# A change to a kernel

A Trainium2 kernel in Tile. Each change is traced through the code before it is run; then its result is given, and at the end why.

## The inputs

From the reference program:

~~~python
D_MODEL = 1024
BATCH = 1
SEQ = 1024
DEPTH = 2
N_EVEN = (DEPTH + 1) // 2
N_ODD = DEPTH // 2
EPS = 1e-6
CONF_WIDTH = D_MODEL // 2
CONF_KERNEL = 31
LRU_WIDTH = D_MODEL // 2
LRU_HEADS = 8
LRU_HEAD_DIM = LRU_WIDTH // LRU_HEADS
LRU_CONV = 4
LRU_C = 8.0
AB_IN = 2 * CONF_WIDTH + 2 * LRU_WIDTH
AB_OUT = CONF_WIDTH + LRU_WIDTH
ML_HEADS = 8
ML_V_DIM = D_MODEL
ML_HEAD_V = ML_V_DIM // ML_HEADS
ML_HEAD_QK = ML_HEAD_V // 2
ML_QK_DIM = ML_HEADS * ML_HEAD_QK
ML_CHUNK = 64
ML_IN = 2 * ML_QK_DIM + 2 * ML_V_DIM + 2 * ML_HEADS
D_FF = int(math.ceil(8 * D_MODEL / 3 / 256)) * 256
kernel_name = 'hybrid_conformer_rglru_mlstm_block'
_drawn_inputs = setup_inputs
def setup_inputs(seed: int = 0) -> dict:
    key = jax.random.key(seed)
    ks = iter(jax.random.split(key, 40))
    def nrm(shape, scale):
        return jax.random.normal(next(ks), shape, jnp.float32) * scale
    def gain(shape):
        return 1.0 + nrm(shape, 0.05)
    lam_u = jax.random.uniform(next(ks), (N_EVEN, LRU_WIDTH), jnp.float32, minval=0.9, maxval=0.999)
    lam_base = lam_u ** (1.0 / LRU_C)
    lru_lambda = jnp.log(lam_base) - jnp.log1p(-lam_base)
    ml_b_in = nrm((N_ODD, ML_IN), 0.02)
    f_bias = jnp.linspace(3.0, 6.0, ML_HEADS, dtype=jnp.float32) + nrm((N_ODD, ML_HEADS), 0.1)
    ml_b_in = ml_b_in.at[:, ML_IN - ML_HEADS:].set(f_bias)
    return {
        'x': nrm((BATCH, SEQ, D_MODEL), 1.0),
        'pre_mix_g': gain((DEPTH, D_MODEL)),
        'post_mix_g': gain((DEPTH, D_MODEL)),
        'pre_ffn_g': gain((DEPTH, D_MODEL)),
        'post_ffn_g': gain((DEPTH, D_MODEL)),
        'ab_w_in': nrm((N_EVEN, D_MODEL, AB_IN), D_MODEL ** -0.5),
        'ab_b_in': nrm((N_EVEN, AB_IN), 0.02),
        'conf_conv_w': nrm((N_EVEN, CONF_KERNEL, CONF_WIDTH), CONF_KERNEL ** -0.5),
        'conf_conv_b': nrm((N_EVEN, CONF_WIDTH), 0.02),
        'conf_ln_g': gain((N_EVEN, CONF_WIDTH)),
        'conf_ln_b': nrm((N_EVEN, CONF_WIDTH), 0.02),
        'lru_conv_w': nrm((N_EVEN, LRU_CONV, LRU_WIDTH), LRU_CONV ** -0.5),
        'lru_conv_b': nrm((N_EVEN, LRU_WIDTH), 0.02),
        'lru_w_a': nrm((N_EVEN, LRU_HEADS, LRU_HEAD_DIM, LRU_HEAD_DIM), LRU_HEAD_DIM ** -0.5),
        'lru_b_a': nrm((N_EVEN, LRU_HEADS, LRU_HEAD_DIM), 0.02),
        'lru_w_x': nrm((N_EVEN, LRU_HEADS, LRU_HEAD_DIM, LRU_HEAD_DIM), LRU_HEAD_DIM ** -0.5),
        'lru_b_x': nrm((N_EVEN, LRU_HEADS, LRU_HEAD_DIM), 0.02),
        'lru_lambda': lru_lambda,
        'ab_w_out': nrm((N_EVEN, AB_OUT, D_MODEL), AB_OUT ** -0.5),
        'ml_w_in': nrm((N_ODD, D_MODEL, ML_IN), D_MODEL ** -0.5),
        'ml_b_in': ml_b_in,
        'ml_head_g': gain((N_ODD, ML_V_DIM)),
        'ml_w_out': nrm((N_ODD, ML_V_DIM, D_MODEL), ML_V_DIM ** -0.5),
        'ffn_w_gate': nrm((DEPTH, D_MODEL, D_FF), D_MODEL ** -0.5),
        'ffn_w_up': nrm((DEPTH, D_MODEL, D_FF), D_MODEL ** -0.5),
        'ffn_w_down': nrm((DEPTH, D_FF, D_MODEL), D_FF ** -0.5),
    }
def setup_inputs(seed=0):
    import zlib
    import numpy as np
    out = dict(_drawn_inputs(seed))
    spreads = {}
    factors = {'lru_b_a': 8.0, 'lru_b_x': 8.0}
    for name, (base, spread) in spreads.items():
        noise = np.random.default_rng([zlib.crc32(name.encode()), seed]).standard_normal(out[name].shape)
        drawn = base * np.exp(spread * noise) if base else spread * noise
        out[name] = __import__('jax').numpy.asarray(drawn.astype(out[name].dtype))
    for name, factor in factors.items():
        out[name] = (out[name] * factor).astype(out[name].dtype)
    return out
~~~

## The kernel

This version passes the check below. Parts that the changes do not touch are left out, as marked.

~~~python
from contextlib import ExitStack
import concourse.bass as bass
import concourse.tile as tile
from concourse import mybir
from concourse.masks import make_identity
from concourse._compat import with_exitstack
F32 = mybir.dt.float32
F32R = mybir.dt.float32r
BF16 = mybir.dt.bfloat16
AF = mybir.ActivationFunctionType
OP = mybir.AluOpType
P = 128
D = 1024
S = 1024
T = 512
NT = 4
KB = 8
EPS = 1e-6
NFF = 22
# ... lines 20 to 30 stand in the diff
                  ("rconv_w", 4 * RK), ("rconv_b", 4), ("b_a", 4), ("b_x", 4), ("lam", 4),
# ... lines 32 to 36 left out
def trunk(ctx: ExitStack, tc: tile.TileContext, x, w_in, w_out, w_gate, w_up, w_down,
          m_in, m_v, m_g, m_out, lru_w, vecs, post_mix, post_ffn, v_bias, out):
    nc = tc.nc
    cp = ctx.enter_context(tc.tile_pool(name="cp", bufs=1))
    wp = ctx.enter_context(tc.tile_pool(name="wp", bufs=4))
    up = ctx.enter_context(tc.tile_pool(name="up", bufs=1))
# ... lines 43 to 50 stand in the diff
        return up.tile(shape, F32, tag="s", name=name, bufs=NS)
    def ps_main(name):
        return pp.tile([P, T], F32, tag="mm", name=name, bufs=4)
    def ps_aux(shape, name):
        return pp.tile(shape, F32, tag="aux", name=name, bufs=4)
    vec = cp.tile([P, NV], F32, tag="vec", name="vec")
    def V(name, i=0, n=1):
        o = VEC[name][0] + i
        return vec[:, o:o + n]
    ident = cp.tile([P, P], F32, tag="ident", name="ident")
# ... lines 61 to 67 left out
    nc.gpsimd.affine_select(out=mask, in_=mask, pattern=[[1, P]], compare_op=OP.is_ge, fill=NEG,
# ... lines 69 to 74 stand in the diff
            self.done = []
            self.used = 0
# ... lines 77 to 87 stand in the diff
        def get(self, n, ahead=2):
            r = []
            for _ in range(n):
                while len(self.done) < min(self.used + 1 + ahead, len(self.src)):
                    self.prep()
                r.append(self.done[self.used])
                self.done[self.used] = None
# ... lines 95 to 104 stand in the diff
    def rstat(src, name, vector=False, junk=None):
        ss = sp.tile([P, 1], F32, tag="ss", name=f"ss{name}", bufs=4)
        if junk is None:
            junk = sp.tile([P, D], BF16, tag="junk", name=f"junk{name}", bufs=1)
        if vector:
            nc.vector.scalar_tensor_tensor(junk, src, 1.0, src, op0=OP.mult, op1=OP.mult,
                                           accum_out=ss)
# ... lines 112 to 118 left out
    def row(src, name):
        t = sp.tile([P, D + 16], F32, tag="row", name=name, bufs=1)
        n = src.shape[-1]
        nc.sync.dma_start(t[:, 0:n], src.partition_broadcast(P))
        return t[:, 0:n]
# ... lines 124 to 128 left out
        xn = unit([P, D], F32, f"xn{name}")
# ... lines 130 to 135 left out
    def to_feature(xn, g, res, name):
        for k in range(KB):
            ps = ps_aux([P, T], f"pt{name}{k}")
            for t in range(NT):
                nc.tensor.transpose(ps[:, t * P:(t + 1) * P], xn[t][:, k * P:(k + 1) * P], ident)
            u = unit([P, 2, T], F32R, f"xT{name}{k}")
            gk = V(*g(k))
            nc.scalar.activation(u[:, 0], ps, AF.Identity, scale=gk)
            nc.vector.scalar_tensor_tensor(u[:, 1], ps, gk, u[:, 0].bitcast(F32), op0=OP.mult,
                                           op1=OP.subtract)
            res.append(u)
            yield
    def prenorm(xs, g, res, name):
        xn = []
# ... lines 150 to 153 left out
    class Out:
        def __init__(self, name):
            self.name = name
            self.y = None
            self.ready = -1
# ... lines 159 to 165 stand in the diff
        for t in range(NT):
            while o.ready < t:
# ... lines 168 to 174 left out
            nc.vector.scalar_tensor_tensor(xt, y, r, xt, op0=OP.mult, op1=OP.add)
            nc.sync.dma_start(dst[rows], xt)
            yield
            xn.append(scaled(xt, f"n{name}{t}"))
# ... lines 179 to 185 stand in the diff
        for t in range(NT):
            while o.ready < t:
                yield
            y = o.y[t]
            rows = slice((h * NT + t) * P, (h * NT + t + 1) * P)
            xt = load_x(src, h * NT + t, f"xr{name}{t}")
            yg = []
            s2 = sp.tile([P, 2], F32, tag="ss2", name=f"ss2{name}{t}", bufs=2)
            for i in range(2):
                c = slice(i * T, (i + 1) * T)
                junk = sp.tile([P, D], BF16, tag="junk", name=f"junk{name}{t}{i}", bufs=1)
                nc.scalar.activation(junk[:, 0:T], y[:, c], AF.Square, scale=1.0 / 32.0,
                                     accum_out=s2[:, i:i + 1])
# ... lines 199 to 210 left out
    def in_block(xT, name):
        (w,) = W.get(1)
        ps = ps_main(f"pi{name}")
        for k in range(KB):
            mm3(ps, (w[0][:, k * P:(k + 1) * P], w[1][:, k * P:(k + 1) * P]),
                (xT[k][:, 0], xT[k][:, 1]), k == 0, k == KB - 1)
        return ps
    def accum_out(o, st, b0, b1, first, last, name, by_t=False):
        np_ = (b1 - b0) // 2
        o.alloc()
        by_t = by_t or (last and np_ == 1)
        ws = {}
# ... lines 223 to 226 left out
        for t, dh in order:
# ... lines 228 to 242 left out
    def src_out(a, chunk):
        b0, b1 = chunk
        W.src += [a[dh, p] for dh in range(2) for p in range(b0 // 2, b1 // 2)]
    class Project:
        def __init__(self, yT, o, chunks):
            self.yT = yT
            self.o = o
            self.chunks = chunks
            self.us = {}
        def prep(self, i):
            for b in range(*self.chunks[i]):
                if b not in self.us:
                    u = unit([P, 2, T], F32R, f"ys{self.o.name}{b}")
                    split(u[:, 0], u[:, 1], self.yT[b])
                    self.us[b] = u
        def st(self, b, t):
            u = self.us[b]
            return (u[:, 0, t * P:(t + 1) * P], u[:, 1, t * P:(t + 1) * P])
        def run(self, before_last=None):
            self.prep(0)
            for i, c in enumerate(self.chunks):
                last = i == len(self.chunks) - 1
                if last and before_last is not None:
# ... lines 266 to 291 stand in the diff
    cy = cp.tile([P, 4, CK - 1], F32, tag="cy", name="cy")
    cr = cp.tile([P, 4, RK - 1], F32, tag="cr", name="cr")
    chs = cp.tile([P, 4], F32, tag="chs", name="chs")
    def log1p_exp(dst, e, shape, pool_tag):
# ... lines 296 to 305 left out
        nc.vector.scalar_tensor_tensor(dst, q, 2.0, dst, op0=OP.mult, op1=OP.mult)
    def lru_consts():
# ... lines 308 to 313 left out
        nc.scalar.activation(e, e, AF.Exp, scale=-1.0)
        log1p_exp(p8, e, [P, 4], "lc")
        nc.vector.tensor_scalar(m, lam, -1.0, 0.0, op0=OP.mult, op1=OP.max)
        nc.vector.tensor_tensor(p8, p8, m, op=OP.add)
        nc.vector.tensor_scalar(n8, p8, -8.0, None, op0=OP.mult)
        nc.vector.tensor_scalar(p8, p8, 8.0, None, op0=OP.mult)
    IN0 = [4, 0, 12, 5, 1, 13, 14, 15, 6, 2, 7, 3, 8, 9, 10, 11]
    class Mix0:
        def __init__(self, h):
            self.h = h
            self.rec = {}
            self.pairs = {}
            self.sig = {}
            self.y = {}
            self.gel = {}
            self.yT = {}
    def pair(m, what, j, n):
        if m.h == 0:
            return small([P, n], f"{what}{m.h}{j}")
        if j % 2 == 0:
            m.pairs[what] = unit([P, 2, 516], F32, f"{what}{m.h}{j}")
        return m.pairs[what][:, j % 2, 0:n]
    def in0(m, xT):
        h = m.h
        for b in IN0:
            ps = in_block(xT, f"a{h}_{b}")
            bias = V("ab_b", b)
            if b >= 12:
# ... lines 342 to 347 left out
                nc.scalar.activation(r[:, RK - 1:], ps, AF.Identity, bias=bias)
                if h == 0:
                    nc.vector.tensor_copy(cr[:, j], r[:, T:T + RK - 1])
                m.rec[j] = r
            elif b >= 8:
                g = pair(m, "gel", b - 8, T)
                nc.scalar.activation(g, ps, AF.Gelu_apprx_tanh, bias=bias)
                m.gel[b - 8] = g
            elif b >= 4:
                g = small([P, T], f"sig{h}{b}")
                nc.scalar.activation(g, ps, AF.Sigmoid, bias=bias)
                m.sig[b - 4] = g
            else:
                y = small([P, CK - 1 + T], f"cy{h}{b}")
# ... lines 362 to 381 left out
    def lru(m, j, res):
# ... lines 383 to 399 left out
        nc.scalar.activation(a, r, AF.Exp, scale=n8[:, j:j + 1])
        nc.scalar.activation(tt, r, AF.Tanh, scale=p8[:, j:j + 1])
# ... lines 402 to 404 left out
        nc.vector.scalar_tensor_tensor(tt, r, 1.0, tt, op0=OP.add, op1=OP.mult)
        nc.scalar.activation(tt, tt, AF.Sqrt)
        yield
        nc.vector.tensor_tensor(i, i, tt, op=OP.mult)
        yield
        nc.vector.tensor_tensor_scan(r, a, i, chs[:, j:j + 1] if h else 0.0, op0=OP.mult,
                                     op1=OP.add)
        if h == 0:
            nc.vector.tensor_copy(chs[:, j:j + 1], r[:, T - 1:T])
        yield
        res[j] = r
    def conformer(m):
        h = m.h
        acc = [small([P, T], f"acc{h}{j}") for j in range(4)]
        todo = list(range(4))
        live = []
        while todo or live:
            while todo and len(live) < 2 and todo[0] in m.y:
                j = todo.pop(0)
                live.append(conv(acc[j], m.y.pop(j), "conv_w", j, CK, V("conv_b", j)))
            for g in list(live):
                if next(g, 0) == 0:
                    live.remove(g)
# ... lines 428 to 456 left out
    def lrus(m):
        res = {}
        for j in range(4):
            while j not in m.rec:
                yield
            yield from lru(m, j, res)
        for j in range(4):
            while j not in m.gel:
                yield
            nc.vector.tensor_tensor(res[j], res[j], m.gel.pop(j), op=OP.mult)
            m.yT[4 + j] = res[j]
            yield
    def mixer0(m):
        if m.h == 0:
            lru_consts()
        gens = [lrus(m), conformer(m)]
        while gens:
            for g in list(gens):
                if next(g, 0) == 0:
                    gens.remove(g)
                yield
# ... lines 478 to 483 left out
    nc.gpsimd.memset(mst, 0.0)
    kb8 = cp.tile([P, 4], F32, tag="kb8", name="kb8")
    d_a = [dp.tile([8, T], F32, tag=f"da{h}", name=f"da{h}") for h in range(2)]
    d_o = [dp.tile([8, P, T], F32, tag=f"do{h}", name=f"do{h}") for h in range(2)]
    d_w = [dp.tile([8, T], F32, tag=f"dw{h}", name=f"dw{h}") for h in range(2)]
    class Mix1:
        def __init__(self, h):
            self.h = h
            self.q = [None] * 4
            self.k = [None] * 4
            self.o = 0
            self.v = None
            self.gates = None
            self.yT = None
    VG = ((0, 3, 384), (3, 3, 384), (6, 2, 272))
    def in1(m, xT):
        h = m.h
        v = [unit([P, 8, 129], F32, f"v{h}{t}") for t in range(NT)]
        gi = sp.tile([P, NT, 40], F32, tag="gi", name=f"gi{h}", bufs=1)
        gf = sp.tile([P, NT, 8], F32, tag="gf", name=f"gf{h}", bufs=1)
# ... lines 504 to 507 left out
        for g0, gn, w_ in reversed(VG):
            for c in range(2):
                ws = W.get(2)
                for t in range(NT):
                    ps = ps_main(f"pv{h}{g0}{c}{t}")
# ... lines 513 to 521 left out
                    add = vb[:, g0 * P:g0 * P + n].rearrange("p (a b) -> p a b", b=P)
                    nc.vector.tensor_tensor(d, p3, add if c == 0 else d, op=OP.add)
                    if w_ > n:
                        for j, d in ((0, gi[:, t, 0:8]), (8, gf[:, t])):
                            add = vb[:, D + j:D + j + 8]
                            nc.vector.tensor_tensor(d, ps[:, n + j:n + j + 8],
                                                    add if c == 0 else d, op=OP.add)
                    yield 2.6 * w_ / T
            m.gates = (gi, gf)
        m.v = v
        for b in range(8):
            ps = in_block(xT, f"mq{h}{b}")
            u = small([P, T], f"qk{h}{b}")
            if b < 4:
                nc.scalar.activation(u, ps, AF.Identity, bias=V("ml_b", b))
                m.q[b] = u
            else:
                nc.scalar.activation(u, ps, AF.Identity, bias=kb8[:, b - 4:b - 3], scale=0.125)
                m.k[b - 4] = u
            yield 5.2
        for b in range(8):
            ps = in_block(xT, f"mo{h}{b}")
            u = small([P, T], f"o{h}{b}")
            nc.scalar.activation(u, ps, AF.Sigmoid, bias=V("ml_b", 8 + b))
# ... lines 546 to 548 left out
    def mlstm(m):
# ... lines 550 to 552 left out
        gi, gf = m.gates
        e = sp.tile([P, NT, 8], F32, tag="ge", name=f"ge{h}", bufs=1)
        l = sp.tile([P, NT, 8], F32, tag="gl", name=f"gl{h}", bufs=1)
        nc.scalar.activation(e, gf, AF.Abs)
        nc.scalar.activation(e, e, AF.Exp, scale=-1.0)
# ... lines 558 to 561 left out
        pg = ps_aux([P, T], f"pgt{h}")
# ... lines 563 to 572 left out
        mm = small([P, T], f"gm{h}")[0:8]
# ... lines 574 to 581 left out
        nc.vector.tensor_tensor(av, b, mm, op=OP.subtract)
# ... lines 583 to 590 left out
        m.yT = []
        for c in range(NT):
            cs = slice(c * P, (c + 1) * P)
            ab = unit([P, 8, P], F32, f"ab{h}{c}")
            nc.sync.dma_start(ab, d_a[h][:, cs].partition_broadcast(P))
            iwb = small([P, 4, P], f"iwb{h}{c}")
            dw = d_w[h].rearrange("(a s) j -> s a j", s=2)
            for s in range(2):
                nc.sync.dma_start(iwb[s * 64:(s + 1) * 64], dw[s, :, cs].partition_broadcast(64))
            pc = ps_aux([P, 40], f"pc{h}{c}")
            nc.tensor.transpose(pc, ce[:, cs], ident[0:40, 0:40])
            cem = sp.tile([P, 40], F32, tag="cem", name=f"cem{h}{c}", bufs=2)
            nc.vector.tensor_copy(cem, pc)
            yield
            pk = ps_aux([P, T], f"pk{h}{c}")
            for i in range(4):
                nc.tensor.transpose(pk[:, i * P:(i + 1) * P], m.k[i][:, cs], ident)
            yield
            for hd in range(8):
                nc.vector.scalar_tensor_tensor(ab[:, hd], ab[:, hd], cem[:, hd:hd + 1], mask,
                                               op0=OP.add, op1=OP.add)
# ... lines 612 to 615 left out
            begin = h == 0 and c == 0
            if not begin:
                qi = small([P, 4, P], f"qi{h}{c}")
                for i in range(4):
                    nc.vector.tensor_tensor(qi[:, i], m.q[i][:, cs], iwb[:, i], op=OP.mult)
            yield
            kw = small([P, 8, 64], f"kw{h}{c}")
            nc.vector.tensor_tensor(kw, pk.rearrange("p (a b) -> p a b", b=64),
                                    ew[:, :, P - 1:P].to_broadcast([P, 8, 64]), op=OP.mult)
            scs = []
            for s in range(2):
                sc = ps_aux([P, 4, P], f"sc{h}{c}{s}")
                for i in range(4):
                    nc.tensor.matmul(sc[:, i], m.k[i][s * 64:(s + 1) * 64, cs],
                                     m.q[i][s * 64:(s + 1) * 64, cs], start=True, stop=True)
                scs.append(sc)
            yield
            pr = unit([P, 8, P], F32, f"pr{h}{c}")
            prv = pr.rearrange("p (i s) j -> p s i j", s=2)
            ewv = ew.rearrange("p (i s) j -> p s i j", s=2)
            for s in range(2):
                nc.vector.tensor_tensor(prv[:, s], scs[s], ewv[:, s], op=OP.mult)
                yield
            yield
            va = unit([P, 8, 128], F32, f"nu{h}{c}")
            den = sp.tile([P, 8], F32, tag="den", name=f"den{h}{c}", bufs=2)
            vt = m.v[c]
            for i in range(4):
                pn = ps_aux([P, 2, 129], f"pn{h}{c}{i}")
                if not begin:
                    nc.tensor.matmul(pn, qi[:, i], cst[:, i], start=True, stop=False)
                for s in range(2):
                    nc.tensor.matmul(pn[:, s], pr[:, 2 * i + s], vt[:, 2 * i + s], start=begin,
# ... lines 649 to 652 left out
            if not (h == 1 and c == NT - 1):
                for i in range(4):
                    pu = ps_aux([P, 2, 129], f"pu{h}{c}{i}")
# ... lines 656 to 676 left out
            nc.vector.tensor_tensor(va, va, rr[:, :, None].to_broadcast([P, 8, 128]), op=OP.mult)
            yield
            oc = unit([P, 8, P], F32, f"oc{h}{c}")
            nc.sync.dma_start(oc, d_o[h][:, :, cs].rearrange("a p j -> p a j"))
            if c == 0:
                m.yT = [small([P, T], f"myT{h}{i}") for i in range(8)]
            yield
            for g in range(2):
                ph = ps_aux([P, 4, P], f"ph{h}{c}{g}")
                for i in range(4):
                    nc.tensor.transpose(ph[:, i], va[:, 4 * g + i], ident)
                for i in range(4):
                    hd = 4 * g + i
                    nc.vector.scalar_tensor_tensor(m.yT[hd][:, cs], ph[:, i],
                                                   V("head_g", hd), oc[:, hd], op0=OP.mult,
                                                   op1=OP.mult)
                yield
# ... lines 694 to 704 stand in the diff
        W.src += [m_in[b] for b in range(16)]
# ... lines 706 to 724 stand in the diff
    sides = []
    def start(gen, pace):
        s = [gen, pace, 0.0]
        sides.append(s)
        return s
# ... lines 730 to 741 left out
    def drain(s):
        if s in sides:
            sides.remove(s)
            for _ in s[0]:
                pass
    def run(gen, n=None):
        for i, cost in enumerate(gen):
            step(cost)
            if n is not None and i + 1 == n:
                return
    def gm(l):
# ... lines 753 to 759 stand in the diff
        pass
# ... lines 761 to 766 stand in the diff
    run(in0(ma, xa))
    drain(nb_)
    gb = in0(mb, xb)
# ... lines 770 to 828 stand in the diff
    import numpy as np
# ... lines 830 to 835 left out
    def pairs(w):
# ... lines 837 to 884 left out
def kernel(**inputs):
# ... lines 886 to 891 left out
    for name in _INS:
        arrays[f"in_{name}"] = lay[name]
        args.append(nc.dram_tensor(f"in_{name}", lay[name].shape, F32, kind="ExternalInput").ap())
    args.append(nc.dram_tensor("out_0", (S, D), F32, kind="ExternalOutput").ap())
# ... lines 896 to 899 left out
~~~

## The check

Each version is built for the chip and then run in the instruction-level simulator with its race detector on. The run must end, and the outputs must be finite and agree with the reference within bounds. A version can fail by a data race, a semaphore race, a deadlock, NaN or inf, wrong values, a read of memory that it has not written, or a refusal by the build. The simulator fills memory that was never written with NaN and refuses most reads of bytes that still belong to an earlier tile. Tile gives a tile its slot at its first write; tiles of one tag take their slots in the order in which the code first writes them, while other ready work may be reordered; a deadlock over slots is found when the kernel is built.

## Change 1, to the kernel above

~~~diff
--- before.py
+++ after.py
@@ -20,11 +20,9 @@
 CK = 31
 RK = 4
 NEG = -1.0e30
-END_CHUNKS = ((0, 4), (4, 8), (8, 12), (12, 14), (14, 18), (18, 22))
 PACE_A = 1.2
-PACE_B = 0.5
-PACE_M = 0.4
-FF_CHUNKS = ((0, 4), (4, 8), (8, 12), (12, 16), (16, 20), (20, 22))
+PACE_B = 1.2
+PACE_M = 1.0
 VEC = {}
 _n = 0
 for _name, _w in (("ab_b", 16), ("conv_w", 4 * CK), ("conv_b", 4), ("ln_g", 4), ("ln_b", 4),
@@ -43,8 +41,8 @@
     sp = ctx.enter_context(tc.tile_pool(name="sp", bufs=2))
     dp = ctx.enter_context(tc.tile_pool(name="dp", bufs=1, space=bass.MemoryType.DRAM))
     pp = ctx.enter_context(tc.tile_pool(name="pp", bufs=4, space=bass.MemoryType.PSUM))
-    NU = 25
-    NS = 26
+    NU = 30
+    NS = 13
     def unit(shape, dt=F32, name="u"):
         return up.tile(shape, dt, tag="u", name=name, bufs=NU)
     def small(shape, name):
@@ -69,6 +67,11 @@
                             base=0, channel_multiplier=-1)
     epsc = cp.tile([P, 1], F32, tag="epsc", name="epsc")
     nc.gpsimd.memset(epsc, EPS)
+    def raw_tile(shape, name):
+        return wp.tile(shape, F32, tag="raw", name=name, bufs=5)
+    def hilo(shape, name):
+        return (wp.tile(shape, F32R, tag="hi", name=f"whi{name}", bufs=4),
+                wp.tile(shape, F32R, tag="lo", name=f"wlo{name}", bufs=4))
     class Stream:
         def __init__(self):
             self.src = []
@@ -77,11 +80,10 @@
         def prep(self):
             i = len(self.done)
             n = self.src[i].shape[-1]
-            raw = wp.tile([P, D], F32, tag="raw", name=f"raw{i}", bufs=3)
+            raw = raw_tile([P, D], f"raw{i}")
             nc.sync.dma_start(raw[:, 0:n], self.src[i])
-            hi = wp.tile([P, D], F32R, tag="hi", name=f"whi{i}", bufs=4)
+            hi, lo = hilo([P, D], f"{i}")
             nc.scalar.copy(hi[:, 0:n], raw[:, 0:n])
-            lo = wp.tile([P, D], F32R, tag="lo", name=f"wlo{i}", bufs=4)
             nc.vector.tensor_tensor(lo[:, 0:n], raw[:, 0:n], hi[:, 0:n].bitcast(F32),
                                     op=OP.subtract)
             self.done.append((hi, lo))
@@ -95,10 +97,11 @@
                 self.used += 1
             return r
     W = Stream()
-    def mm3(ps, l, r, first, last):
-        nc.tensor.matmul(ps, l[0], r[0], start=first, stop=False)
-        nc.tensor.matmul(ps, l[0], r[1], start=False, stop=False)
-        nc.tensor.matmul(ps, l[1], r[0], start=False, stop=last)
+    def mm3(ps, l, r, first, last, more=False):
+        kw = {"skip_group_check": True} if more else {}
+        nc.tensor.matmul(ps, l[0], r[0], start=first, stop=False, **kw)
+        nc.tensor.matmul(ps, l[0], r[1], start=False, stop=False, **kw)
+        nc.tensor.matmul(ps, l[1], r[0], start=False, stop=last, **kw)
     def split(dst_hi, dst_lo, src):
         nc.scalar.copy(dst_hi, src)
         nc.vector.tensor_tensor(dst_lo, src, dst_hi.bitcast(F32), op=OP.subtract)
@@ -159,7 +162,7 @@
         def alloc(self):
             if self.y is None:
                 self.y = [unit([P, D], F32, f"y{self.name}{t}") for t in range(NT)]
-    def sandwich(o, src, dst, g_row, h, g_next, res, wait=0):
+    def sandwich(o, src, dst, g_row, h, g_next, feature, wait=0):
         name = o.name
         gr = row(g_row, f"gr{name}")
         xn = []
@@ -179,7 +182,9 @@
             yield
         for _ in range(wait):
             yield
-        yield from to_feature(xn, g_next, res, f"n{name}")
+        yield from feature(xn, g_next, f"n{name}")
+    def into(res):
+        return lambda xn, g, name: to_feature(xn, g, res, name)
     def sandwich_last(o, src, dst, g_row, h):
         name = o.name
         gr = row(g_row, f"gr{name}")
@@ -266,26 +271,275 @@
                     before_last()
                 self.prep(i)
                 yield from accum_out(self.o, self.st, *c, i == 0, last, f"{self.o.name}{c[0]}")
-    def ffn(xT, o, chunks=FF_CHUNKS, by_t=False):
-        name = o.name
-        hT = {}
-        def st(b, t):
-            return (hT[b][:, 0, t * P:(t + 1) * P], hT[b][:, 1, t * P:(t + 1) * P])
-        for b0, b1 in chunks:
-            for f in range(b0, b1):
-                pg = in_block(xT, f"g{name}{f}")
-                sg = small([P, T], f"sg{name}{f}")
-                nc.scalar.activation(sg, pg, AF.Silu)
-                yield 5.2
-                pu = in_block(xT, f"u{name}{f}")
-                hf = small([P, T], f"hf{name}{f}")
-                nc.vector.tensor_tensor(hf, sg, pu, op=OP.mult)
-                u = unit([P, 2, T], F32R, f"h{name}{f}")
-                split(u[:, 0], u[:, 1], hf)
-                hT[f] = u
-                yield 5.2
-            yield from accum_out(o, st, b0, b1, b0 == 0, b1 == NFF, f"{name}{b0}",
-                                 by_t)
+    HP = NFF // 2
+    TT = nc.vector.tensor_tensor
+    class Ffn:
+        def __init__(self, l):
+            self.l = l
+            self.xa = []
+            self.ops = {n: [] for n in ("s2", "s3", "s1", "a22", "s4")}
+            self.d_x = dp.tile([KB, P, T], F32, tag=f"fx{l}", name=f"fx{l}")
+            self.d_p = dp.tile([HP, 2, P, T], F32, tag=f"fp{l}", name=f"fp{l}")
+            self.d_s = {n: dp.tile([HP, P, T], F32, tag=f"f{n}{l}", name=f"f{n}{l}")
+                        for n in ("a11", "a12", "a22", "s1", "s2", "s3", "s4")}
+            self.d_t = {n: dp.tile([HP, P, T], F32, tag=f"f{n}{l}", name=f"f{n}{l}")
+                        for n in ("t1", "t2", "t3", "t4")}
+        def feature_a(self, xn, g, name):
+            for k in range(KB):
+                ps = ps_aux([P, T], f"pt{name}{k}")
+                for t in range(NT):
+                    nc.tensor.transpose(ps[:, t * P:(t + 1) * P], xn[t][:, k * P:(k + 1) * P], ident)
+                u = unit([P, 2, T], F32R, f"xT{name}{k}")
+                gk = V(*g(k))
+                nc.scalar.activation(u[:, 0], ps, AF.Identity, scale=gk)
+                f = small([P, T], f"xf{name}{k}")
+                nc.scalar.activation(f, ps, AF.Identity, scale=gk)
+                nc.sync.dma_start(self.d_x[k], f)
+                nc.vector.scalar_tensor_tensor(u[:, 1], ps, gk, u[:, 0].bitcast(F32), op0=OP.mult,
+                                               op1=OP.subtract)
+                self.xa.append(u)
+                yield
+        def feature_b(self, xn, g, name):
+            for k in range(KB // 2):
+                b, a = [], []
+                for i in (k, k + KB // 2):
+                    ps = ps_aux([P, T], f"pt{name}{i}")
+                    for t in range(NT):
+                        nc.tensor.transpose(ps[:, t * P:(t + 1) * P], xn[t][:, i * P:(i + 1) * P],
+                                            ident)
+                    f = small([P, T], f"xb{name}{i}")
+                    nc.scalar.activation(f, ps, AF.Identity, scale=V(*g(i)))
+                    b.append(f)
+                    f = small([P, T], f"xa{name}{i}")
+                    nc.sync.dma_start(f, self.d_x[i])
+                    a.append(f)
+                yield
+                s1 = small([P, T], f"xs{name}{k}")
+                TT(s1, b[0], b[1], op=OP.add)
+                TT(b[0], a[0], b[0], op=OP.subtract)
+                TT(a[0], s1, a[0], op=OP.subtract)
+                TT(a[1], a[1], a[0], op=OP.subtract)
+                yield
+                for n, f in (("s2", a[0]), ("s3", b[0]), ("s1", s1), ("a22", b[1]), ("s4", a[1])):
+                    u = unit([P, 2, T], F32R, f"x{n}{name}{k}")
+                    split(u[:, 0], u[:, 1], f)
+                    self.ops[n].append(u)
+                yield
+        def product(self, ps, w, x, first):
+            for k in range(KB // 2):
+                mm3(ps, (w[0][:, k * P:(k + 1) * P], w[1][:, k * P:(k + 1) * P]),
+                    (x[k][:, 0], x[k][:, 1]), first and k == 0, k == KB // 2 - 1, not first)
+        def phase0(self, ms):
+            l = self.l
+            for m in ms:
+                ws = W.get(2)
+                ps = []
+                for i in range(2):
+                    p = ps_main(f"p1{l}{m}{i}")
+                    self.product(p, (ws[i][0][:, 0:T], ws[i][1][:, 0:T]), self.xa[:4], True)
+                    f = small([P, T], f"p1f{l}{m}{i}")
+                    nc.scalar.copy(f, p)
+                    nc.sync.dma_start(self.d_p[m, i], f)
+                    ps.append(p)
+                    yield 2.8
+                for i in range(2):
+                    self.product(ps[i], (ws[i][0][:, T:], ws[i][1][:, T:]), self.xa[4:], False)
+                    if i == 0:
+                        sg = small([P, T], f"sg{l}{m}")
+                        nc.scalar.activation(sg, ps[0], AF.Silu)
+                    else:
+                        TT(sg, ps[1], sg, op=OP.mult)
+                        nc.sync.dma_start(self.d_s["a11"][m], sg)
+                    yield 2.8
+        def prep1(self, m, kind):
+            l = self.l
+            name = f"{l}{m}{'gu'[kind]}"
+            ri = raw_tile([P, D], f"ri{name}")
+            rj = raw_tile([P, D], f"rj{name}")
+            src = (w_gate, w_up)[kind]
+            nc.sync.dma_start(ri, src[l, m])
+            nc.sync.dma_start(rj, src[l, m + HP])
+            t23 = unit([P, 2, T], F32, f"t23{name}")
+            t14 = unit([P, 2, T], F32, f"t14{name}")
+            sub = nc.gpsimd.tensor_tensor
+            sub(t14[:, 0], rj[:, 0:T], ri[:, 0:T], op=OP.subtract)
+            sub(t23[:, 0], rj[:, T:], t14[:, 0], op=OP.subtract)
+            sub(t23[:, 1], rj[:, T:], rj[:, 0:T], op=OP.subtract)
+            sub(t14[:, 1], ri[:, T:], t23[:, 0], op=OP.subtract)
+            res = {}
+            for (x, y), t in ((("t2", "t3"), t23), (("t1", "t4"), t14)):
+                hi, lo = hilo([P, 2, T], x + name)
+                split(hi, lo, t)
+                res[x] = (hi[:, 0], lo[:, 0])
+                res[y] = (hi[:, 1], lo[:, 1])
+            hi, lo = hilo([P, T], "b" + name)
+            split(hi, lo, rj[:, T:])
+            res["b22"] = (hi, lo)
+            return res
+        def phase1(self, ms):
+            l = self.l
+            todo = [(m, kind) for m in ms for kind in range(2)]
+            w = self.prep1(*todo[0])
+            for n, (m, kind) in enumerate(todo):
+                name = f"{l}{m}{kind}"
+                w_next = self.prep1(*todo[n + 1]) if n + 1 < len(todo) else None
+                u2 = small([P, T], f"u2{name}")
+                nc.sync.dma_start(u2, self.d_p[m, kind])
+                a = ps_main(f"pa{name}")
+                self.product(a, w["t2"], self.ops["s2"], True)
+                TT(u2, a, u2, op=OP.add)
+                yield 2.8
+                b = ps_main(f"pb{name}")
+                self.product(b, w["t3"], self.ops["s3"], True)
+                u3 = small([P, T], f"u3{name}")
+                TT(u3, b, u2, op=OP.add)
+                yield 2.8
+                c = ps_main(f"pc{name}")
+                self.product(c, w["t1"], self.ops["s1"], True)
+                TT(u3, c, u3, op=OP.add)
+                if kind == 0:
+                    nc.scalar.activation(u3, u3, AF.Silu)
+                else:
+                    TT(u3, u3, g22, op=OP.mult)
+                    nc.sync.dma_start(self.d_s["a22"][m], u3)
+                yield 2.8
+                self.product(b, w["t4"], self.ops["a22"], False)
+                c21 = small([P, T], f"c21{name}")
+                TT(c21, b, u2, op=OP.add)
+                if kind == 0:
+                    nc.scalar.activation(c21, c21, AF.Silu)
+                else:
+                    TT(c21, c21, g21, op=OP.mult)
+                yield 2.8
+                self.product(c, w["b22"], self.ops["s4"], False)
+                TT(u2, c, u2, op=OP.add)
+                if kind == 0:
+                    nc.scalar.activation(u2, u2, AF.Silu)
+                    g12, g21, g22 = u2, c21, u3
+                else:
+                    TT(u2, u2, g12, op=OP.mult)
+                    self.sums(m, u2, c21, u3)
+                yield 2.8
+                w = w_next
+        def sums(self, m, h12, h21, h22):
+            l, d = self.l, self.d_s
+            h11 = small([P, T], f"h11{l}{m}")
+            nc.sync.dma_start(h11, d["a11"][m])
+            nc.sync.dma_start(d["a12"][m], h12)
+            s1 = small([P, T], f"s1{l}{m}")
+            TT(s1, h21, h22, op=OP.add)
+            nc.sync.dma_start(d["s1"][m], s1)
+            TT(h21, h11, h21, op=OP.subtract)
+            nc.sync.dma_start(d["s3"][m], h21)
+            TT(h11, s1, h11, op=OP.subtract)
+            nc.sync.dma_start(d["s2"][m], h11)
+            s4 = small([P, T], f"s4{l}{m}")
+            TT(s4, h12, h11, op=OP.subtract)
+            nc.sync.dma_start(d["s4"][m], s4)
+        def quarter(self, i, dh, m):
+            f = i * HP + m
+            return w_down[self.l, dh, f // 2][:, (f % 2) * T:(f % 2 + 1) * T]
+        def down_sums(self):
+            l = self.l
+            sub = nc.gpsimd.tensor_tensor
+            for m in range(HP):
+                q = []
+                for i in range(2):
+                    b = unit([P, 2, T], F32, f"wq{l}{m}{i}")
+                    for dh in range(2):
+                        nc.sync.dma_start(b[:, dh], self.quarter(i, dh, m))
+                    q.append(b)
+                t = [unit([P, 2, T], F32, f"wt{l}{m}{i}") for i in range(2)]
+                sub(t[0][:, 0], q[0][:, 1], q[0][:, 0], op=OP.subtract)
+                sub(t[0][:, 1], q[1][:, 1], t[0][:, 0], op=OP.subtract)
+                nc.sync.dma_start(self.d_t["t2"][m], t[0][:, 1])
+                nc.sync.dma_start(self.d_t["t1"][m], t[0][:, 0])
+                sub(t[1][:, 0], q[1][:, 1], q[0][:, 1], op=OP.subtract)
+                nc.sync.dma_start(self.d_t["t3"][m], t[1][:, 0])
+                sub(t[1][:, 1], q[1][:, 0], t[0][:, 1], op=OP.subtract)
+                nc.sync.dma_start(self.d_t["t4"][m], t[1][:, 1])
+                yield
+        def prep2(self, x, w, m, deep):
+            name = f"{self.l}{x}{m}"
+            raw = raw_tile([P, 2, T], f"r2{name}")
+            nc.sync.dma_start(raw[:, 0], self.d_s[x][m])
+            if isinstance(w, str):
+                nc.sync.dma_start(raw[:, 1], self.d_t[w][m])
+            else:
+                nc.sync.dma_start(raw[:, 1], self.quarter(*w, m))
+            if deep:
+                hi = unit([P, 2, T], F32R, f"dhi{name}")
+                lo = unit([P, 2, T], F32R, f"dlo{name}")
+            else:
+                hi, lo = hilo([P, 2, T], "d" + name)
+            split(hi, lo, raw)
+            return hi, lo
+        def down(self, ps, x, w, first, by_t=False):
+            def mm(m, t, h):
+                hi, lo = h
+                c = slice(t * P, (t + 1) * P)
+                mm3(ps[t], (hi[:, 0, c], lo[:, 0, c]), (hi[:, 1], lo[:, 1]), first and m == 0,
+                    m == HP - 1, not first)
+            if by_t:
+                hs = [self.prep2(x, w, m, m >= 4) for m in range(HP)]
+                for t in range(NT):
+                    for m in range(HP):
+                        mm(m, t, hs[m])
+                    yield t
+                return
+            for m in range(HP):
+                h = self.prep2(x, w, m, False)
+                for t in range(NT):
+                    mm(m, t, h)
+                yield None
+        def phase2(self, oa, ob, by_t=False):
+            l = self.l
+            oa.alloc()
+            ob.alloc()
+            lo, hi = slice(0, T), slice(T, 2 * T)
+            ya, yb = oa.y, ob.y
+            for _ in self.down_sums():
+                pass
+            a = [ps_main(f"d1{l}{t}") for t in range(NT)]
+            for _ in self.down(a, "a11", (0, 0), True):
+                yield 2.8
+            u2 = [small([P, T], f"v2{l}{t}") for t in range(NT)]
+            for t in range(NT):
+                nc.scalar.copy(u2[t], a[t])
+            b = [ps_aux([P, T], f"d6{l}{t}") for t in range(NT)]
+            for _ in self.down(b, "s2", "t2", True):
+                yield 2.8
+            for t in range(NT):
+                TT(u2[t], b[t], u2[t], op=OP.add)
+            for _ in self.down(a, "a12", (1, 0), False):
+                yield 2.8
+            for t in range(NT):
+                nc.scalar.copy(ya[t][:, lo], a[t])
+            b = [ps_aux([P, T], f"d5{l}{t}") for t in range(NT)]
+            for _ in self.down(b, "s1", "t1", True):
+                yield 2.8
+            for t in range(NT):
+                nc.scalar.copy(yb[t][:, hi], b[t])
+            for _ in self.down(b, "s4", (1, 1), False):
+                yield 2.8
+            for t in range(NT):
+                TT(ya[t][:, hi], b[t], u2[t], op=OP.add)
+                oa.ready = t
+            a = [ps_main(f"d7{l}{t}") for t in range(NT)]
+            for _ in self.down(a, "s3", "t3", True):
+                yield 2.8
+            for t in range(NT):
+                TT(yb[t][:, hi], a[t], yb[t][:, hi], op=OP.add)
+                TT(yb[t][:, hi], yb[t][:, hi], u2[t], op=OP.add)
+            for t in self.down(a, "a22", "t4", False, by_t):
+                if t is not None:
+                    TT(yb[t][:, lo], a[t], u2[t], op=OP.add)
+                    ob.ready = t
+                yield 7.7 if by_t else 2.8
+            if not by_t:
+                for t in range(NT):
+                    TT(yb[t][:, lo], a[t], u2[t], op=OP.add)
+                    ob.ready = t
     lw = cp.tile([P, 8, P], F32, tag="lw", name="lw")
     n8 = cp.tile([P, 4], F32, tag="n8", name="n8")
     p8 = cp.tile([P, 4], F32, tag="p8", name="p8")
@@ -694,11 +948,9 @@
     def src_proj(a, chunks):
         for c in chunks:
             src_out(a, c)
-    def src_ffn(l, chunks=FF_CHUNKS):
-        for c in chunks:
-            for f in range(*c):
-                W.src += [w_gate[l, f], w_up[l, f]]
-            src_out(w_down[l], c)
+    def src_ffn(l, ms):
+        for m in ms:
+            W.src += [w_gate[l, m], w_up[l, m]]
     def src_in1():
         W.src += [m_g[p] for p in range(4)]
         W.src += [m_v[g, p] for g in (1, 0) for p in range(4)]
@@ -706,19 +958,23 @@
     CUT = 12
     OUT0 = ((4, 8), (0, 4))
     OUT1 = ((0, 4), (4, 8))
+    EARLY = range(0, 7)
+    LATE = range(7, HP)
     W.src += [w_in[b] for b in IN0] + [w_in[b] for b in IN0[:CUT]]
     src_proj(w_out, OUT0)
     W.src += [w_in[b] for b in IN0[CUT:]]
-    src_ffn(0)
+    src_ffn(0, EARLY)
     src_proj(w_out, OUT0)
+    src_ffn(0, LATE)
     src_in1()
-    src_ffn(0)
+    src_in1()
+    o_part = W.src[-8:]
+    del W.src[-8:]
     src_proj(m_out, OUT1)
-    src_in1()
-    src_ffn(1, FF_CHUNKS[:-1])
+    W.src += o_part
+    src_ffn(1, EARLY)
     src_proj(m_out, OUT1)
-    src_ffn(1, FF_CHUNKS[-1:])
-    src_ffn(1, END_CHUNKS)
+    src_ffn(1, LATE)
     x1 = dp.tile([S, D], F32, tag="x1", name="x1")
     x2 = dp.tile([S, D], F32, tag="x2", name="x2")
     x3 = dp.tile([S, D], F32, tag="x3", name="x3")
@@ -753,7 +1009,7 @@
         return lambda k: ("g_mix", 8 * l + k)
     def gf(l):
         return lambda k: ("g_ffn", 8 * l + k)
-    xa, xb, xfa, xfb, xma, xmb, xga, xgb = ([] for _ in range(8))
+    xa, xb, xma, xmb = ([] for _ in range(4))
     xs = [load_x(x, t, f"x0{t}") for t in range(NT)]
     nc.sync.dma_start(vec, vecs)
     for _ in prenorm(xs, gm(0), xa, "a0"):
@@ -761,6 +1017,7 @@
     def second():
         xs = [load_x(x, NT + t, f"x1{t}") for t in range(NT)]
         yield from prenorm(xs, gm(0), xb, "b0")
+    f0, f1 = Ffn(0), Ffn(1)
     ma, mb = Mix0(0), Mix0(1)
     nb_ = start(second(), 0.5)
     sa = start(mixer0(ma), PACE_A)
@@ -770,59 +1027,50 @@
     run(gb, CUT)
     until(sa, lambda: all(4 + j in ma.yT for j in range(4)))
     oa = Out("oA")
-    ga = start(sandwich(oa, x, x1, post_mix[0:1], 0, gf(0), xfa), 1.2)
+    ga = start(sandwich(oa, x, x1, post_mix[0:1], 0, gf(0), f0.feature_a), 1.2)
     run(Project(ma.yT, oa, OUT0).run(lambda: drain(sa)))
+    sb = start(mixer0(mb), PACE_B)
     run(gb)
     drain(ga)
-    sb = start(mixer0(mb), PACE_B)
-    fa = Out("fA")
-    run(ffn(xfa, fa, FF_CHUNKS[:-1]))
+    run(f0.phase0(EARLY))
     drain(sb)
     ob = Out("oB")
-    p = Project(mb.yT, ob, OUT0)
-    p.prep(0)
-    run(ffn(xfa, fa, FF_CHUNKS[-1:]))
-    p.prep(1)
-    ga = start(sandwich(fa, x1, x2, post_ffn[0:1], 0, gm(1), xma, 8), 1.0)
-    run(p.run())
+    gb = start(sandwich(ob, x, x1, post_mix[0:1], 1, gf(0), f0.feature_b), 1.0)
+    run(Project(mb.yT, ob, OUT0).run())
+    run(f0.phase0(LATE))
+    drain(gb)
+    run(f0.phase1(range(HP)))
+    fa, fb = Out("fA"), Out("fB")
+    ga = start(sandwich(fa, x1, x2, post_ffn[0:1], 0, gm(1), into(xma), 8), 1.0)
+    run(f0.phase2(fa, fb))
     drain(ga)
-    gb = start(sandwich(ob, x, x1, post_mix[0:1], 1, gf(0), xfb), 1.0)
+    gb = start(sandwich(fb, x1, x2, post_ffn[0:1], 1, gm(1), into(xmb), 8), 1.0)
     na, nb = Mix1(0), Mix1(1)
     run(in1(na, xma))
     drain(gb)
     sa = start(mlstm(na), PACE_M)
-    fb = Out("fB")
-    run(ffn(xfb, fb, FF_CHUNKS[:-1]))
+    gb = in1(nb, xmb)
+    run(gb, 32)
     drain(sa)
     pa = Out("pA")
-    p = Project(na.yT, pa, OUT1)
-    p.prep(0)
-    run(ffn(xfb, fb, FF_CHUNKS[-1:]))
-    p.prep(1)
-    gb = start(sandwich(fb, x1, x2, post_ffn[0:1], 1, gm(1), xmb, 8), 1.0)
-    run(p.run())
-    drain(gb)
-    ga = start(sandwich(pa, x2, x3, post_mix[1:2], 0, gf(1), xga), 1.0)
-    run(in1(nb, xmb))
+    ga = start(sandwich(pa, x2, x3, post_mix[1:2], 0, gf(1), f1.feature_a), 1.2)
+    run(Project(na.yT, pa, OUT1).run())
+    run(gb)
     drain(ga)
     sb = start(mlstm(nb), PACE_M)
-    ea = Out("eA")
-    run(ffn(xga, ea, FF_CHUNKS[:-1]))
+    run(f1.phase0(EARLY))
     drain(sb)
     pb = Out("pB")
-    p = Project(nb.yT, pb, OUT1)
-    p.prep(0)
-    gb = start(sandwich(pb, x2, x3, post_mix[1:2], 1, gf(1), xgb, 4), 1.0)
-    p.prep(1)
-    run(p.run())
-    run(ffn(xga, ea, FF_CHUNKS[-1:]))
+    gb = start(sandwich(pb, x2, x3, post_mix[1:2], 1, gf(1), f1.feature_b), 1.0)
+    run(Project(nb.yT, pb, OUT1).run())
+    run(f1.phase0(LATE))
     drain(gb)
+    run(f1.phase1(range(HP)))
+    ea, eb = Out("eA"), Out("eB")
     ga = start(sandwich_last(ea, x3, out, post_ffn[1:2], 0), 0.2)
-    eb = Out("eB")
-    run(ffn(xgb, eb, END_CHUNKS[:-1]))
+    gb = start(sandwich_last(eb, x3, out, post_ffn[1:2], 1), 1.0)
+    run(f1.phase2(ea, eb, True))
     drain(ga)
-    gb = start(sandwich_last(eb, x3, out, post_ffn[1:2], 1), 1.0)
-    run(ffn(xgb, eb, END_CHUNKS[-1:], True))
     drain(gb)
     assert W.used == len(W.src)
 def _layout(i):
~~~

### Trace

1. The diff, in order.
- Constants: `END_CHUNKS` and `FF_CHUNKS` go; `PACE_B` and `PACE_M` rise.
- Pools: `NU` 25→30 (tag "u"), `NS` 26→13 (tag "s"); "raw" goes from 3 to 5 slots, and "hi"/"lo" stay at 4 through `raw_tile`/`hilo`.
- `mm3` gains `more`; `sandwich` takes a `feature` callback, and `into` wraps `to_feature`.
- `ffn` becomes `class Ffn`: DRAM scratch `d_x`, `d_p`, `d_s`, `d_t`; `feature_a`/`feature_b`, `phase0`, `prep1`, `phase1`, `sums`, `down_sums`, `prep2`, `down`, `phase2`; tags "mm" and "aux".
- `src_ffn` and the `W.src` order change; so does the driver order, with `run(gb, 32)` of `in1(nb)` beside `mlstm(na)`.

2. Space. The largest "u" tile is [P,8,129] or [P,2,516] fp32, 4128 bytes. The largest "s" tile is CK-1+T = 542 fp32, 2168 bytes, 2176 if rounded to 32. Growth: 5*4128 = 20640 for "u", 2*4096 = 8192 for "raw", less 13*2176 = 28288 for "s". Net is about +544 bytes. The remaining tiles are partly in left-out lines, so the total cannot be formed. The printed lines show no overflow.

3. `more` in `mm3`. `product(ps, w, x, first)` with `first=False` issues start=False at k=0. In `phase0`, `self.product(ps[i], ..., self.xa[4:], False)` continues the bank that the first half opened with start=True. The Trainium skill (PSUM) says that a matmul without the first flag adds where the written bit is set, and that reads by other engines leave the bits alone. Each tile holds a whole bank of its own ([P,512] fp32 = 2 KiB), so no other group clears the bits. The read `nc.scalar.copy(f, p)` between the halves is a tracked tile dependency. This closes as legal.

4. PSUM slots. In `phase1`, a, b and c are three live "mm" tiles of 4. In `phase2`, a takes 4 of "mm" and b takes 4 of "aux". The second b (`d5`) waits until `TT(u2[t], b[t], u2[t])` has read the first. `sandwich` as a side generator needs "aux" only in its feature step, and its `wait` of 8 plus the `ready` loop bear on that. No cycle is visible in those lines.

5. Algebra of the seven products. t1 = rj0-ri0, t2 = rj1-t1, t3 = rj1-rj0 and t4 = ri1-t2, while the x side forms s1 = b0+b1, s3 = a0-b0, s2 = s1-a0, s4 = a1-s2. This is the Winograd form. u2 = a11b11+s2t2 and u3 = u2+s3t3, then C22 = u3+s1t1, C12 = u2+s1t1+s4·b22, C21 = u2+s3t3+a22·t4. In the code `c` already holds s1t1 when `b22` is added, and `b` already holds s3t3 when `t4` is added. The signs agree. `g12, g21, g22` are set on kind 0 before kind 1 reads them, since `todo` puts kind 0 first for each m.

6. DRAM scratch. `d_p[m, kind]` is written in `phase0` for EARLY 0..6 and LATE 7..10, all 11 before `phase1`. `d_x` is written by `feature_a` and read by `feature_b`, after `drain(ga)`. `d_t` is filled by `down_sums`, run out before its first read. Every read has an earlier writer under the same name.

7. New GpSimd operands. `sub(t14[:, 0], rj[:, 0:T], ri[:, 0:T], ...)` uses SBUF only, so the rule that GpSimd has no PSUM access is met.

8. "u" slots in `feature_b`: `xa` 8, `xn` 4, and ops 5 per k. Before k=3 that is 8+4+15 = 27. The transposes of k=3 are the last readers of xn, then 5 more give 28. At most 30, though `Project` units overlap some of this; no contradiction follows.

9. Stream order. The second `src_in1()` loses its last 8 entries (the o blocks) to after `m_out`. In the driver, `run(gb, 32)` covers 3*2*4 = 24 yields of the v groups plus 8 of q/k, exactly the part before the o blocks. Then come the Project and `run(gb)`. The order matches.

10. "s" slots: can 13 hold what `mlstm` needs? `in1` writes `u = small([P, T], f"qk{h}{b}")` for b = 0..7, kept in `m.q` and `m.k`: 8 slots. At c=0 `m.yT = [small([P, T], f"myT{h}{i}") for i in range(8)]` is created, and each is first written by the `scalar_tensor_tensor` into `m.yT[hd][:, cs]`. They stay live until every c has written its columns and `Project` has read them.
 - The q and k tiles are read again at c = 1, 2, 3: `nc.tensor.transpose(pk[...], m.k[i][:, cs], ident)`, `qi[:, i]` from `m.q[i][:, cs]`, and the `sc` matmuls. None of the 8 can be released at c=0.
 - Demand is 8+8 = 16 against 13. With q and k in place at most 5 myT tiles find a slot, so `myT{h}5` waits for a release at the latest.

11. Could reordering release q and k early? The c=1 multiplies that read q write `qi{h}1`, a tag "s" tile first written after all eight myT tiles. Tiles of one tag are first written in code order, so `qi` cannot overtake `myT5`. The c=1 reads of k go into `pk` and `sc`, "aux" tiles that come after the `ph` tiles of c=0; the second `ph` (g=1, hd 4..7) is freed only once the blocked myT writes have read it. The last q readers, at c=3, sit behind that too. So `myT5` waits for q/k to be released, and q/k wait for work placed behind `myT5`. The cycle closes on every schedule. With `NS = 26` the same 16, plus `iwb`, `qi` and `kw`, makes 19 and fits.

12. The new driver makes it worse. `run(gb, 32)` writes `qk1` 0..7 while `mlstm(na)` is a side job, which puts 8 more long-lived "s" tiles in the queue. Their readers come in `mlstm(nb)`, started later. Live need is up to 24 plus temporaries.

13. The earlier stage is tight too: `run(gb, CUT)` leaves four `cy1` tiles unread until `mixer0(mb)`, beside eight `yT` tiles of `ma`, 12 of 13, with lru temporaries whose lines are partly left out. That may block even sooner, and would be the same kind of fault.

14. Weighing. The arithmetic, DRAM order and PSUM flags hold. The slot cycle on tag "s" is certain from the printed lines and is found while the kernel is built. The competing risk is the space growth of about 544 bytes, for which no overflow can be shown. The forecast is a deadlock over slots.

Verdict before the run: it deadlocks (chance of passing: 3 in 100).

### Result

The version deadlocked.

~~~text
DeadlockException: Deadlock detected!
Tile myT04_9501 (needed by I-9533, InstTensorScalarPtr from kernel.py::944) is waiting for a slot of tag 's' of pool 'up' (bufs=13); all of that tag's slots are held by ce0_9172, myT00_9497, myT01_9498, myT02_9499, myT03_9500, qk00_8512, qk01_8545, qk02_8578, qk03_8611, qk04_8644, qk05_8677, qk06_8710, qk07_8743.
Tile grpB_12137 (needed by I-12138, InstDMACopy from kernel.py::125) is waiting for a slot of tag 'row' of pool 'sp' (bufs=1); all of that tag's slots are held by grpA_10329.
Tile pimq14_9952 (needed by I-9953, InstMatmult from kernel.py::102) is waiting for a slot of tag 'mm' of pool 'pp' (bufs=4); all of that tag's slots are held by pimq10_9702, pimq11_9757, pimq12_9826, pimq13_9890.
Tile whi118_10073 (needed by I-10075, InstTensorCopy from kernel.py::86) is waiting for a slot of tag 'hi' of pool 'wp' (bufs=4); all of that tag's slots are held by whi114_9822, whi115_9886, whi116_9948, whi117_10007.
Tile raw123_10379 (needed by I-10380, InstDMACopy from kernel.py::84) is waiting for a slot of tag 'raw' of pool 'wp' (bufs=5); all of that tag's slots are held by raw118_10071, raw119_10138, raw120_10303, raw121_10309, raw122_10373.
If the tiles on a line above must be live at the same time, raise bufs= for their tag or give some of them another tag.
  line 1144, in kernel: with _tile.TileContext(nc, schedule_with_timeline_sim=True) as tc:
~~~

## Trying a fix

Steps 10 and 11 found it: tag "s" with 13 slots. The message adds `ce0`, so eight `qk0` plus `ce0` leave four, and `myT04` waits. `NS = 13` set it off. Packing q and k in pairs in tag "u" frees eight slots for `in1` of both halves.

~~~diff
--- before.py
+++ after.py
@@ -786,5 +786,7 @@
         for b in range(8):
             ps = in_block(xT, f"mq{h}{b}")
-            u = small([P, T], f"qk{h}{b}")
+            if b % 2 == 0:
+                qk = unit([P, 2, T], F32, f"qk{h}{b}")
+            u = qk[:, b % 2]
             if b < 4:
                 nc.scalar.activation(u, ps, AF.Identity, bias=V("ml_b", b))
~~~

Tag "s" then carries `ce`, eight `myT` and two or three of `iwb`, `qi`, `kw`: at most 12 of 13. Tag "u" gains four tiles per half: eight `xmb`, eight v, eight q/k tiles and about four chunk temporaries make 28 of 30, and beside `feature_a` also 28. No space is added. The risk lies in left-out units and in the second half's stages, which the first fault hid, as well as in values never yet compared. Chance of passing: 72 in 100.

The patched version deadlocked.

~~~text
DeadlockException: Deadlock detected!
Tile greA_15413 (needed by I-15414, InstDMACopy from kernel.py::125) is waiting for a slot of tag 'row' of pool 'sp' (bufs=1); all of that tag's slots are held by greB_15392.
Tile sreB0_16875 (needed by I-16876, InstTensorTensor from kernel.py::209) is waiting for a slot of tag 'sr' of pool 'sp' (bufs=4); all of that tag's slots are held by sreA0_16490, sreA1_16547, sreA2_16585, sreA3_16642.
If the tiles on a line above must be live at the same time, raise bufs= for their tag or give some of them another tag.
  line 1146, in kernel: with _tile.TileContext(nc, schedule_with_timeline_sim=True) as tc:
~~~

### A second try, on top of the first

The first fault is gone: neither "s" nor "u" is named, and another fault shows that it hid. `sandwich_last` takes `gr = row(...)` at its first step, and "row" has one slot. The change starts `ga` at pace 0.2 and `gb` at 1.0 before `phase2`; likely `step`, which is left out, pays by pace, so `greB` (15392) is written before `greA` (15414). `greB` is held until the half `eb` is scaled. `sreB0` also waits, on "sr", whose four slots hold `sreA0` to `sreA3`; those likely wait for readers that need `greA`, and `greA` waits for `greB`, whose readers first write the `yg` tiles of `eb`, in tag "s" behind those of `ea`, which need `greA`. One repair is to put `greA` first. Advancing `ga` once does so with no space, keeps both side jobs, and a second "row" slot would cost 4160 bytes. Elsewhere each sandwich is drained before the next starts.

~~~diff
--- before.py
+++ after.py
@@ -1071,4 +1071,5 @@
     ea, eb = Out("eA"), Out("eB")
     ga = start(sandwich_last(ea, x3, out, post_ffn[1:2], 0), 0.2)
+    next(ga[0])
     gb = start(sandwich_last(eb, x3, out, post_ffn[1:2], 1), 1.0)
     run(f1.phase2(ea, eb, True))
~~~

With `oa.ready` at -1 the added step writes `greA` and stops at the first yield, so `greB` queues behind it. The four `sreA` tiles already come before `sreB0`, so the half `ea` can finish and release the row; then `eb` proceeds. No tile is added. Left-out lines could still tie a tile of `ea` behind a blocked one of `eb`, and values and races remain unchecked, since both failures came while building. Chance of passing: 80 in 100.

The patched version passed the check.

The run confirms both patches for the check; the patched version was not run on a chip. It is a cure: `greB` queues behind `greA`, and both side jobs stay, so nothing of the change is given up. "`greA` (15414)" should read 15413; 15414 is its DMA. The links through `step` and the "sr" readers were guesses at left-out lines. "At most 12 of 13" leaves out `p1f` and `sg` beside `mlstm(nb)`. "With `oa.ready` at -1" should name `ea.ready`; the driver's own `oa` is an earlier `Out`.

## Why change 1 failed

The rule behind both faults is the stated slot order: tiles of one tag are first written in the order in which the code writes them, and a slot is held until its tile's last reader. When every slot of a tag is held by tiles whose last readers wait behind a later tile of that tag, no slot is released. In the passing kernel `NS = 26` protected the mLSTM lines, with nine slots to spare beyond the 17 long-lived tiles.

The second fault is the same rule across two tags: a tile of one job may not hold the only slot of "row" while that job waits, on another tag, for a job that still needs the row. What protected `sandwich_last` before the change was the driver, which called `drain(ga)` before it started `gb`, so the two rows never met. The change starts both before `phase2`, and the second message shows that the later half took the row first. That the faster pace let it do so is only likely, since `step` is left out.

On a chip. The build stops while the instructions are being ordered, so no program exists and nothing reaches a chip.

The trace in hindsight. The forecast was right, by the cause of the first message. Steps 10 and 11 decided it. Step 11 is false in "So `myT5` waits": myT04 waits, because ce0 holds a slot that step 10's "8+8 = 16" leaves out; the count is 17. Its "aux" argument is weak: one stuck `ph` leaves three of four slots, so the "s" order through `qi01` carries the case. Step 11's "makes 19" becomes 20 with ce0, still within 26.

Step 13, resting partly on left-out lines, is settled: the build got past that stage. Step 12's further demand was real, though its 24 is 25 with ce0, and it came behind `myT04`; the qk1 tiles hold no slot in the first message, and the patched version moves them to tag "u". Step 2's space doubt is settled too, since the patched version passed with the pools of the change. No step followed tag "row" through the two `sandwich_last` jobs, so the second fault went unseen.

To carry over. When a change cuts a tag's `bufs`, count the tiles of that tag that live across a whole loop, small ones such as `ce` included, and check whether their last readers need a tile of the same tag that is first written later. When it starts two side jobs together, check which of them first writes each tag that they share, and whether it can hold the slots while it waits for the other.
